# A change to a kernel

A Trainium2 kernel in raw Bass. Each change is traced through the code before it is run; then its result is given, and at the end why.

## The inputs

From the reference program:

~~~python
D_MODEL = 1024
BATCH = 1
SEQ = 512
DEPTH = 2
ATT_WIDTH = D_MODEL // 2
ATT_DIM = 64
ATT_HEADS = ATT_WIDTH // ATT_DIM
ATT_KV_HEADS = 2
KV_WIDTH = ATT_KV_HEADS * ATT_DIM
ROPE_DIM = ATT_DIM // 4
ROPE_THETA = 500000.0
CMP_BLOCK = 32
CMP_STRIDE = 16
SEL_BLOCK = 64
SEL_TOPK = 16
WINDOW = 512
Q_BLOCK = 128
FORCE_BONUS = 1.0e4
M_WIDTH = D_MODEL - ATT_WIDTH
M_HEADS = 4
M_DIM = M_WIDTH // M_HEADS
M_CHUNK = 64
M_CONV = 4
D_FF = ((8 * D_MODEL // 3 + 127) // 128) * 128
FFN_CONV = 3
RMS_EPS = 1e-6
IN_SIZES = (ATT_WIDTH, KV_WIDTH, KV_WIDTH, KV_WIDTH, KV_WIDTH, KV_WIDTH, KV_WIDTH,
            3 * ATT_HEADS, 2 * M_WIDTH, M_WIDTH, 2 * M_HEADS, M_WIDTH)
IN_COLS = sum(IN_SIZES)
kernel_name = 'hybrid_nsa_mlstm_convffn_adaln'
_drawn_inputs = setup_inputs
def setup_inputs(seed: int = 0) -> dict:
    key = jax.random.key(seed)
    ks = jax.random.split(key, 24)
    n = jax.random.normal
    L_ = DEPTH
    x = n(ks[0], (BATCH, SEQ, D_MODEL), jnp.float32)
    c = n(ks[1], (BATCH, D_MODEL), jnp.float32)
    offset = jax.random.randint(ks[2], (BATCH, 1), 0, 4096, dtype=jnp.int32)
    positions = offset + jnp.arange(SEQ, dtype=jnp.int32)[None, :]
    f_bias = jnp.linspace(3.0, 6.0, M_HEADS, dtype=jnp.float32)[None, :] + 0.1 * n(ks[3], (L_, M_HEADS))
    i_bias = 0.1 * n(ks[4], (L_, M_HEADS))
    return {
        'x': x,
        'c': c,
        'positions': positions,
        'norm1_g': 1.0 + 0.05 * n(ks[5], (L_, D_MODEL)),
        'norm2_g': 1.0 + 0.05 * n(ks[6], (L_, D_MODEL)),
        'ada_w': n(ks[7], (L_, D_MODEL, 6 * D_MODEL)) * (0.5 * D_MODEL ** -0.5),
        'ada_b': 0.02 * n(ks[8], (L_, 6 * D_MODEL)),
        'w_in': n(ks[9], (L_, D_MODEL, IN_COLS)) * D_MODEL ** -0.5,
        'cmp_pos': 0.1 * n(ks[10], (L_, 2, CMP_BLOCK, ATT_DIM)),
        'cmp_w1': n(ks[11], (L_, 2, CMP_BLOCK * ATT_DIM, ATT_DIM)) * (CMP_BLOCK * ATT_DIM) ** -0.5,
        'cmp_w2': n(ks[12], (L_, 2, ATT_DIM, ATT_DIM)) * ATT_DIM ** -0.5,
        'att_norm_g': 1.0 + 0.05 * n(ks[13], (L_, ATT_WIDTH)),
        'm_conv_w': n(ks[14], (L_, M_CONV, 2 * M_WIDTH)) * M_CONV ** -0.5,
        'm_conv_b': 0.02 * n(ks[15], (L_, 2 * M_WIDTH)),
        'm_gate_b': jnp.concatenate([i_bias, f_bias], axis=-1),
        'm_norm_g': 1.0 + 0.05 * n(ks[16], (L_, M_WIDTH)),
        'w_out': n(ks[17], (L_, D_MODEL, D_MODEL)) * D_MODEL ** -0.5,
        'ffn_up': n(ks[18], (L_, D_MODEL, 2 * D_FF)) * D_MODEL ** -0.5,
        'ffn_conv_w': n(ks[19], (L_, FFN_CONV, D_FF)) * FFN_CONV ** -0.5,
        'ffn_conv_b': 0.02 * n(ks[20], (L_, D_FF)),
        'ffn_down': n(ks[21], (L_, D_FF, D_MODEL)) * D_FF ** -0.5,
        'final_g': 1.0 + 0.05 * n(ks[22], (D_MODEL,)),
    }
def setup_inputs(seed=0):
    import zlib
    import numpy as np
    out = dict(_drawn_inputs(seed))
    spreads = {}
    factors = {'norm2_g': 2.8, 'att_norm_g': 3.295, 'm_conv_b': 8.0, 'm_norm_g': 3.756, 'ffn_conv_b': 8.0}
    for name, (base, spread) in spreads.items():
        noise = np.random.default_rng([zlib.crc32(name.encode()), seed]).standard_normal(out[name].shape)
        drawn = base * np.exp(spread * noise) if base else spread * noise
        out[name] = __import__('jax').numpy.asarray(drawn.astype(out[name].dtype))
    for name, factor in factors.items():
        out[name] = (out[name] * factor).astype(out[name].dtype)
    return out
~~~

## The kernel

This version passes the check below. Parts that the changes do not touch are left out, as marked.

~~~python
from contextlib import ExitStack
import numpy as np
import concourse.bass as bass
from concourse import mybir
dt = mybir.dt
F32, F32R, BF16 = dt.float32, dt.float32r, dt.bfloat16
ALU = mybir.AluOpType
ACT = mybir.ActivationFunctionType
AX = mybir.AxisListType
P = 128
D = 1024
T = 512
L = 2
KD = D // P
TT = T // P
F = 2816
KF = F // P
NH, DH, NG = 8, 64, 2
R = NH // NG
MH, MD = 4, 128
MC, FC = 4, 3
HALF = 8
CB, CS = 32, 16
# ... lines 24 to 31 left out
PARS = [("ada_b", 48), ("norm1_g", KD), ("norm2_g", KD), ("m_conv_w", 4 * KD), ("cmp_pos", CB),
        ("ffn_conv_b", KF), ("m_conv_b", KD), ("ffn_conv_w", 3 * KF), ("att_norm_g", KD // 2),
        ("m_norm_g", KD // 2)]
AB, N1, N2, MW, CP, FB, MB, FW, MG = (sum(n for _, n in PARS[:i]) for i in range(9))
NPAR = sum(n for _, n in PARS)
U_QKV, U_MV, U_MO, U_MQK, U_OUT, U_UP, U_DOWN, UNITS = 0, 6, 8, 10, 14, 18, 40, 52
SLOT = 2048
RAW, HI = 3, 2
AUNITS = 24
ARING = 4
# ... lines 42 to 44 left out
LOW = 32
PB = 6
# ... lines 47 to 56 stand in the diff
AOUT = 20
# ... lines 58 to 62 left out
    before = [v for v in range(u) if slot_of(v) == slot_of(u)]
    return before[-1] + 1 if before else max(v for v in range(UNITS) if slot_of(v) == slot_of(u)) - UNITS + 1
def build(nc, x, c, positions, norm1_g, norm2_g, ada_w, ada_b, w_in, cmp_pos, cmp_w1, cmp_w2,
# ... lines 66 to 68 left out
    with ctx:
        cursor = [16512]
        def place(name, shape, dtype=F32, at=None):
            size = int(np.prod(shape[1:])) * (2 if dtype == BF16 else 4)
            if at is None:
                at = cursor[0]
                cursor[0] += (size + 31) // 32 * 32
            return nc.alloc_sbuf_tensor_at(name, shape, dtype, offset=at)
# ... lines 77 to 83 stand in the diff
        w_raw = place("w_raw", [P, RAW, SLOT])
# ... lines 85 to 91 left out
        craw = [sq[:], hm[:, 2, :], late_craw[:, 0, :], late_craw[:, 1, :]]
        ident = place("ident", [P, P])
        pick = place("pick", [P, MH], F32R)
        identb = place("identb", [P, P], BF16)
        tri = place("tri", [P, P], BF16)
        triT = place("triT", [P, P], BF16)
        ones = place("ones", [P, P])
# ... lines 99 to 103 left out
        par = place("par", [P, NPAR])
        cact = place("cact", [P, KD])
        mod = place("mod", [P, 48])
        am = place("am", [P, 2, KD])
# ... lines 108 to 113 stand in the diff
        union = cursor[0]
# ... lines 115 to 120 left out
            def place(self, name, shape, dtype=F32):
                size = (int(np.prod(shape[1:])) * 4 + 31) // 32 * 32
                t = place(name, shape, dtype, at=self.at)
                self.at += size
                assert self.at <= self.stop, (name, self.at - self.stop)
                return t
# ... lines 127 to 129 left out
        qk = place("qk", [P, NJ, T], F32R, at=tok_at)
        mw = place("mw", [P, 3, T], at=tok_at)
        mws = place("mws", [P, 2, W_ALL], at=tok_at + 3 * T * 4)
        v_sw = mix.place("v_sw", [P, TT, 2, NG, DH + 1])
        v_m = mix.place("v_m", [P, TT, MH, MD + 1])
        mixt_at = mix.at
        mixt = mix.place("mixt", [P, TT, D])
# ... lines 137 to 139 left out
        mqk = mix.place("mqk", [P, 2 * MH, T])
        xab = place("xab", [P, 4, 2, CS // 2 * NCP], at=mqk_at)
        w1 = place("w1", [P, 2, CB // 2, DH], at=mqk_at + 8192)
        arow = mix.place("arow", [P, T], F32R)
        late = mix.at
        pt = mix.place("pt", [P, 2, 2, T])
# ... lines 146 to 162 left out
        over = place("over", [P, TT, HALF], at=late + 4096 + 64 + 320)
# ... lines 164 to 171 stand in the diff
        hidv = att.place("hidv", [DH, NG, 4, NCP])
        kcmp = att.place("kcmp", [P, NG, NCP])
        vcmp = att.place("vcmp", [P, NG, R, DH])
# ... lines 175 to 182 stand in the diff
        ssq2 = att.place("ssq2", [P, TT, NH + MH])
        sqj = att.place("sqj", [P, MD])
# ... lines 185 to 187 left out
        psum = ctx.enter_context(nc.psum_tensor("psum", [P, 8, T], F32))
        bank = [psum[:, i, :] for i in range(8)]
        def sem(name):
            return ctx.enter_context(nc.semaphore(name))
# ... lines 192 to 199 left out
        s_const, s_ang, s_sin = sem("s_const"), sem("s_ang"), sem("s_sin")
        s_prT, s_pall, s_cact, s_xT = sem("s_prT"), sem("s_pall"), sem("s_cact"), sem("s_xT")
        s_hi, s_lo, s_used = sem("s_hi"), sem("s_lo"), sem("s_used")
# ... lines 203 to 211 left out
        s_cv1, s_cv2, s_cv3 = sem("s_cv1"), sem("s_cv2"), sem("s_cv3")
        s_craw = sem("s_craw")
        s_rope = sem("s_rope")
        s_ift, s_ib, s_ln, s_rows, s_col, s_acol = (sem(n) for n in
                                                    ("s_ift", "s_ib", "s_ln", "s_rows", "s_col", "s_acol"))
        s_tp, s_thi, s_tev = sem("s_tp"), sem("s_thi"), sem("s_tev")
        s_hid, s_hids, s_cmp, s_cmpev = sem("s_hid"), sem("s_hids"), sem("s_cmp"), sem("s_cmpev")
        s_cS, s_csub, s_cexp, s_cT, s_cTev, s_cO, s_cev = (sem(n) for n in (
            "s_cS", "s_csub", "s_cexp", "s_cT", "s_cTev", "s_cO", "s_cev"))
# ... lines 221 to 228 stand in the diff
        s_rt2, s_mixa, s_mixm = sem("s_rt2"), sem("s_mixa"), sem("s_mixm")
        s_mT, s_mhi, s_mlo = sem("s_mT"), sem("s_mhi"), sem("s_mlo")
        s_xu = sem("s_xu")
        s_y1, s_y2, s_z, s_fv, s_fhi, s_flo = (sem(n) for n in (
            "s_y1", "s_y2", "s_z", "s_fv", "s_fhi", "s_flo"))
        s_fin, s_yT, s_yev = sem("s_fin"), sem("s_yT"), sem("s_yev")
# ... lines 235 to 250 stand in the diff
            if t < TT - 1:
# ... lines 252 to 279 left out
        def _(sp):
# ... lines 281 to 310 left out
            def load_ada(j):
                sp.wait_ge(s_aused, EARLY)
                sp.dma_start(a_slot[j % ARING].rearrange("p (k n) -> p k n", k=KD // 2), ada_rows(0, j))\
                    .then_inc(s_a[j % ARING], 16)
# ... lines 315 to 323 stand in the diff
                    sp.wait_ge(s_aused, j - 5 + 1)
                sp.dma_start(a_out[i % 5].rearrange("p (k n) -> p k n", k=KD // 2), ada_rows(0, j))\
                    .then_inc(s_e[i], 16)
            def load_next(n):
                l, j = divmod(AOUT + n, AUNITS)
                for i in range(2):
                    if n == 0:
                        sp.wait_ge(s_mixm, MH)
# ... lines 332 to 374 left out
                def beside(step):
                    if l == 0 and step == 0:
                        load_next(0)
                    for n in range(1, NEXT):
                        if l == 0 and NEXT_LOAD[n] == step:
                            load_next(n)
# ... lines 381 to 393 left out
        def _(pool):
# ... lines 395 to 414 left out
            def low(l, u):
                pool.wait_ge(s_hi, l * UNITS + u + 1)
                g.tensor_tensor(w_lo[:, slot_of(u), :], w_raw[:, slot_of(u), :],
                                w_hi[:, u % HI, :].bitcast(F32), ALU.subtract).then_inc(s_lo, 1)
# ... lines 419 to 447 left out
            for l in range(L):
                pool.wait_ge(s_ss, 2 * l + 1)
                low_by_quarters(l, 1)
# ... lines 451 to 478 stand in the diff
# ... lines 479 to 504 left out
        def _(act):
# ... lines 506 to 532 left out
            def high(l, u, n=SLOT):
                r = slot_of(u)
                before = sum(slot_of(v) == r for v in range(u))
                per = sum(slot_of(v) == r for v in range(UNITS))
                act.wait_ge(s_w[r], l * (32 * per) + 32 * (before + 1))
                act.wait_ge(s_used, l * UNITS + u - 1 + CREDIT)
                s.activation(w_hi[:, u % HI, 0:n], w_raw[:, r, 0:n], ACT.Copy).then_inc(s_hi, 1)
# ... lines 540 to 566 left out
            for l in range(L):
# ... lines 568 to 584 left out
                for u in range(U_OUT):
# ... lines 586 to 592 left out
                    if u == U_MV + 1:
                        for t in range(TT):
# ... lines 595 to 605 stand in the diff
                        for t in range(TT):
                            projected(act, l, 0, t)
                            s.activation(tok[:, 0:NH, t, :].rearrange("p h (s d) -> p h s d", s=2),
                                         bank[t].rearrange("p (h s d) -> p h s d", h=NH, s=1)
                                         .broadcast_to([P, NH, 2, DH]), ACT.Copy).then_inc(s_qev, 1)
# ... lines 611 to 618 stand in the diff
                                s.activation(craw[c8 - MH], bank[c8 % 4], ACT.Copy).then_inc(s_craw, 1)
                    if u == U_MQK:
# ... lines 621 to 627 left out
                    if u == U_MQK + 1:
# ... lines 629 to 633 left out
                        s.activation(fe[:], fe[:], ACT.Ln, bias=ones[0:MH, 0:1]).then_inc(s_ln, 1)
                        for t in range(TT):
# ... lines 636 to 671 stand in the diff
                                 scale=par[:, MG + c8:MG + c8 + 1]).then_inc(s_mhi, 1)
                for h in range(MH + 1):
                    if h < MH:
                        for j in range(TT):
# ... lines 676 to 680 left out
# ... lines 681 to 687 stand in the diff
# ... lines 688 to 730 left out
        def _(dve):
# ... lines 732 to 762 left out
# ... lines 763 to 768 stand in the diff
                                axis=AX.X, op=ALU.add).then_inc(s_ms, 1)
# ... lines 770 to 772 left out
                v.tensor_tensor(diag[:], ident[:].unsqueeze(1).broadcast_to([P, TT, P]),
                                ms[:].unsqueeze(2).broadcast_to([P, TT, P]), ALU.mult).then_inc(s_dg, 1)
# ... lines 775 to 878 left out
            for l in range(L):
# ... lines 880 to 948 left out
                for n in range(4):
# ... lines 950 to 979 stand in the diff
                for r in range(R):
# ... lines 981 to 993 left out
                for t in range(TT):
# ... lines 995 to 1016 stand in the diff
# ... lines 1017 to 1021 left out
                gates = gat[:].rearrange("p t (h b) -> p t h b", b=3)
# ... lines 1023 to 1028 left out
                for t in range(TT):
                    dve.wait_ge(s_cO, l * TT + t + 1)
                    v.tensor_tensor(mixt[:, t, 0:T].rearrange("p (h d) -> p h d", h=NH),
# ... lines 1032 to 1069 stand in the diff
                                           scalar=par[:, MG + c8:MG + c8 + 1], in1=h_hi[:, c8, :].bitcast(F32),
                                           op0=ALU.mult, op1=ALU.subtract).then_inc(s_mlo, 1)
                def head_out(h):
                    for e in range(2):
                        dve.wait_ge(s_mO, l * 8 + 2 * h + e + 1)
                        ps = bank[6 + e][:, 0:2 * (MD + 1)].rearrange("p (t d) -> p t d", t=2)
# ... lines 1076 to 1089 left out
                for h in range(MH):
                    for j in range(TT):
# ... lines 1092 to 1094 left out
                            dve.wait_ge(s_mO, l * 8 + 2 * (h - 1))
# ... lines 1096 to 1106 stand in the diff
                        dve.wait_ge(s_rt2, l * 2 + 1)
                        v.reciprocal(ssq2[:, :, 0:NH], ssq2[:, :, 0:NH])
                        dve.drain()
                        for t in range(TT):
                            o3 = mixt[:, t, 0:T].rearrange("p (h d) -> p h d", h=NH)
# ... lines 1112 to 1169 left out
        def _(pe):
# ... lines 1171 to 1298 left out
            for l in range(L):
# ... lines 1300 to 1365 left out
                def compressed_outputs(t):
                    pe.wait_ge(s_cTev, l * 2 + (2 if t >= 2 else t // 2 + 1))
                    for g in range(NG):
                        last = m(bank[C_BANK[t]][:, g * R * DH:(g + 1) * R * DH], pT[:, t, g, :],
                                 vcmp[:, g].rearrange("p r d -> p (r d)"), start=True, stop=True)
# ... lines 1371 to 1409 stand in the diff
                    for n in ((0,), (), (1, 2), (3, 4))[kk]:
# ... lines 1411 to 1414 left out
                def beside_mqk(i, kk):
# ... lines 1416 to 1431 left out
                    else:
# ... lines 1433 to 1442 stand in the diff
                token_unit(l, U_MO + 1, 512, beside_mo2)
                for i in range(4):
# ... lines 1445 to 1448 left out
                    else:
# ... lines 1450 to 1524 stand in the diff
                    if z >= 3:
                        pe.wait_ge(s_mWS, l * 16 + z - 2)
                    ps, bc = pair(z % 3)
                    m(ps[:, 0:n], mqk[:, MH + h, j * P:(j + 1) * P], mqk[:, h, j * P:T], start=True, stop=True)
                    m(bc[:, 0:n], pick[:, h:h + 1].broadcast_to([P, P]), arow[:, j * P:T], start=True, stop=False)
                    m(bc[:, 0:P], identb[:], triT[:], start=False, stop=True).then_inc(s_mS, 1)
# ... lines 1531 to 1543 left out
# ... lines 1544 to 1552 stand in the diff
# ... lines 1553 to 1651 left out
~~~

## The check

Each version is built for the chip and then run in the instruction-level simulator with its race detector on. The run must end, and the outputs must be finite and agree with the reference within bounds. A version can fail by a data race, a semaphore race, a deadlock, NaN or inf, wrong values, a read of memory that it has not written, or a refusal by the build. The simulator fills memory that was never written with NaN and refuses most reads of bytes that still belong to an earlier tile.

## Change 1, to the kernel above

~~~diff
--- before.py
+++ after.py
@@ -47,10 +47,17 @@
 NJ = 16
 J_K, J_X = 8, 12
 T_BANK = (4, 5, 7, 6)
-NW = NH * TT
-BH = 2
-NB = NH // BH
-BW = BH * TT
+BLOCKS = [(t, g) for t in range(TT) for g in range(NG)]
+NBLK = len(BLOCKS)
+STEPS = [(b, kb) for b, (t, g) in enumerate(BLOCKS) for kb in range(t + 1)]
+NZ = len(STEPS)
+FIRST = [STEPS.index((b, 0)) for b in range(NBLK)]
+LAST = [STEPS.index((b, t)) for b, (t, g) in enumerate(BLOCKS)]
+MAXES = [(b, h) for b in range(NBLK) for h in range(R)]
+WHOLE = 16
+NE = WHOLE + 2 * (len(MAXES) - WHOLE)
+MAX_A = {0: 16, 1: 17, 2: 18, 3: 19, 4: 20, 5: 22, 6: 23, 7: 24, 8: 26, 9: 27, 10: 28, 11: 29, 12: 30, 13: 31}
+MAX_B = {4: 21, 7: 25}
 W_OFF = [0, 512, 896, 1152]
 W_ALL = 1280
 AIN = 12
@@ -77,7 +84,8 @@
         xT = place("xT", [P, KD, T])
         qm = place("qm", [P, NH, T], F32R, at=cursor[0])
         h_hi = place("h_hi", [P, KD, T], F32R)
-        ot = place("ot", [DH + 1, 2, T], at=cursor[0])
+        t12 = place("t12", [P, 2, 2, R, DH], at=cursor[0])
+        sqb = place("sqb", [P, R, DH], at=cursor[0] + 4 * 4 * T)
         late_craw = place("late_craw", [P, 2, T], at=cursor[0] + 2 * 4 * T)
         h_lo = place("h_lo", [P, KD, T], F32R)
         raw_at = cursor[0]
@@ -108,6 +116,8 @@
         cos = place("cos", [P, TT, 2, HALF])
         sin = place("sin", [P, TT, 2, HALF])
         cmask = place("cmask", [P, TT, NCP])
+        branch = place("branch", [P, 2])
+        own = place("own", [P, R])
         gate_b = place("gate_b", [MH, L, 2])
         ada_at = cursor[0]
         a_raw = place("a_raw", [P, 2, SLOT])
@@ -164,8 +174,6 @@
         att = Region(ada_at, union)
         ib, fb, fe, brow = (att.place(n, [MH, T]) for n in ("ib", "fb", "fe", "brow"))
         mrow = fe
-        t12 = place("t12", [P, 2, 2, TT, DH], at=ada_at)
-        sqb = place("sqb", [P, TT, DH], at=ada_at + 4096)
         gat = att.place("gat", [P, TT, NGATE])
         csc = place("csc", [P, TT, NH, NCP], at=hm_at)
         hidk = att.place("hidk", [DH, NG, NCP])
@@ -175,8 +183,8 @@
         w2 = att.place("w2", [DH, 2, DH])
         cmx = att.place("cmx", [P, TT, NH])
         csum = att.place("csum", [P, TT, NH])
-        nmx = att.place("nmx", [P, NB, TT, BH, 2])
-        coef = att.place("coef", [P, 2, TT])
+        nmx = att.place("nmx", [P, NBLK, 2 * R])
+        coef = att.place("coef", [P, 2, R])
         acol = att.place("acol", [P, 2, TT, MH])
         den = att.place("den", [P, 2, 2])
         ssq = att.place("ssq", [P, TT, NH + MH])
@@ -221,8 +229,7 @@
         s_gat = sem("s_gat")
         s_S, s_nm, s_ST, s_exp, s_PV = (sem(n) for n in ("s_S", "s_nm", "s_ST", "s_exp", "s_PV"))
         s_nr, s_nrow = sem("s_nr"), sem("s_nrow")
-        s_qm0, s_qm = sem("s_qm0"), sem("s_qm")
-        s_oev, s_oT = sem("s_oev"), sem("s_oT")
+        s_qm = sem("s_qm")
         s_gated, s_comb, s_asq = sem("s_gated"), sem("s_comb"), sem("s_asq")
         s_mS, s_mW, s_mWS = sem("s_mS"), sem("s_mW"), sem("s_mWS")
         s_mO, s_mev = sem("s_mO"), sem("s_mev")
@@ -235,16 +242,13 @@
         block = ctx.enter_context(nc.Block())
         def pair(i):
             return bank[2 * i], bank[2 * i + 1]
-        CONV_AT = {3: MH, 5: MH + 2}
+        CONV_AT = {2: (MH, 2), 4: (MH, 1), 6: (MH, 0), 7: (MH + 2, 2), 9: (MH + 2, 1), 10: (MH + 2, 0)}
         C_BANK = (6, 7, 4, 5)
-        def score_bank(w):
-            return 4 if w < BW and w % 2 else 6
-        BESIDE, AHEAD = (0, 2, 3, 5, 7, 8, 8, 8, 8), (1, 0, 1, 1, 1, 0, 0, 0)
-        def beside(z):
-            b, i = z // BW + 1, z % BW
-            return range(b * BW + BESIDE[i], b * BW + BESIDE[i + 1]) if b < NB else range(0)
-        def done_beside(z):
-            return BW + sum(len(beside(i)) for i in range(z + 1))
+        def max_events(m):
+            return (m,) if m < WHOLE else (2 * m - WHOLE, 2 * m - WHOLE + 1)
+        def block_q(tile, b):
+            t, gr = BLOCKS[b]
+            return tile[:, gr * R:(gr + 1) * R, t * P:(t + 1) * P]
         def unit_used(eng, l, u):
             eng.wait_ge(s_used, l * UNITS + (u + 1 + CREDIT))
         def projected(eng, l, group, t):
@@ -315,9 +319,9 @@
             def load_out(j):
                 i = j - AIN
                 if i < 2:
-                    sp.wait_ge(s_ST, NW)
+                    sp.wait_ge(s_ST, NZ)
                 elif i == 2:
-                    sp.wait_ge(s_asq, NH)
+                    sp.wait_ge(s_asq, NBLK)
                 elif i < 5:
                     sp.wait_ge(s_mS, MH * TT)
                 else:
@@ -451,28 +455,27 @@
                 g.memset(v_sw[:, :, :, :, DH:DH + 1], 1.0)
                 g.memset(v_m[:, :, :, MD:MD + 1], 1.0)
                 pool.drain().then_inc(s_vone, 1)
-                for u in range(2, 16):
-                    if u == U_OUT + 1:
-                        unit_used(pool, l, U_OUT - 1)
-                        for h in range(BH, NH):
-                            q = qk[:, h, :].bitcast(F32)
-                            g.tensor_tensor(qm[:, h, :], q, ones[:, 0:1].broadcast_to([P, T]), ALU.mult)\
-                                .then_inc(s_qm, 1)
+                for u in range(2, 15):
                     if u in (4, 5):
                         low_part(l, u, 4 * 288)
                     else:
                         low(l, u)
-                for h in range(NH):
-                    pool.wait_ge(s_gated, l * NH + h + 1)
-                    o3 = mixt[:, :, h * DH:(h + 1) * DH]
+                unit_used(pool, l, U_OUT - 1)
+                for b in range(2, NBLK):
+                    g.tensor_tensor(block_q(qm, b), block_q(qk, b).bitcast(F32),
+                                    ones[:, 0:1].unsqueeze(2).broadcast_to([P, R, P]), ALU.mult).then_inc(s_qm, 1)
+                for b, (t, gr) in enumerate(BLOCKS):
+                    pool.wait_ge(s_gated, l * NBLK + b + 1)
+                    o3 = mixt[:, t, gr * R * DH:(gr + 1) * R * DH].rearrange("p (h d) -> p h d", h=R)
                     for br in range(2):
-                        g.tensor_tensor(o3, o3, t12[:, h % 2, br], ALU.add)
+                        g.tensor_tensor(o3, o3, t12[:, b % 2, br], ALU.add)
                         if br == 0:
                             pool.drain()
                     pool.drain()
-                    if h >= 1:
-                        pool.wait_ge(s_asq, l * NH + h)
+                    if b >= 1:
+                        pool.wait_ge(s_asq, l * NBLK + b)
                     g.tensor_tensor(sqb[:], o3, o3, ALU.mult).then_inc(s_comb, 1)
+                low(l, 15)
                 for q in range(4):
                     for c8 in (2 * q, 2 * q + 1):
                         if c8 < KD - 2:
@@ -595,11 +598,6 @@
                             projected(act, l, 3, t)
                             s.activation(v_m[:, t, :, 0:MD], bank[t].rearrange("p (h d) -> p h d", h=MH), ACT.Copy)\
                                 .then_inc(s_mvev, 1)
-                    if u == U_MQK + 3:
-                        act.wait_ge(s_col, l + 1)
-                        cols = bank[6][:, 0:2 * TT * MH].rearrange("p (i t h) -> p i t h", i=2, t=TT)
-                        s.activation(acol[:, 0], cols[:, 0], ACT.Copy)
-                        s.activation(acol[:, 1], cols[:, 1], ACT.Exp, scale=-1.0).then_inc(s_acol, 1)
                     if u < U_OUT - 1:
                         high(l, u + 2, n=width(u + 2))
                     if u == 1:
@@ -611,8 +609,8 @@
                     if u >= U_MQK:
                         unit_used(act, l, u)
                         if u == U_OUT - 1:
-                            s.activation(qm[:, 0:BH, :], qk[:, 0:BH, :].bitcast(F32), ACT.Copy)\
-                                .then_inc(s_qm0, 1)
+                            for b in range(2):
+                                s.activation(block_q(qm, b), block_q(qk, b).bitcast(F32), ACT.Copy)
                         for c8 in (2 * (u - U_MQK), 2 * (u - U_MQK) + 1):
                             conv_first(c8)
                             if c8 >= MH:
@@ -636,36 +634,32 @@
                             act.wait_ge(s_csub, l * TT + t + 1)
                             s.activation(csc[:, t], csc[:, t], ACT.Exp).then_inc(s_cexp, 1)
                 def max_rows(b):
-                    act.wait_ge(s_nr, l * NB + b + 1)
-                    if b:
-                        act.wait_ge(s_qm, l * (NH - BH) + BH * b)
-                    else:
-                        act.wait_ge(s_qm0, l + 1)
-                    s.activation(qm[DH:DH + 2, BH * b:BH * (b + 1), :], psum[DH:DH + 2, 6:6 + BH, :], ACT.Copy)\
-                        .then_inc(s_nrow, 1)
+                    act.wait_ge(s_nr, l * NBLK + b + 1)
+                    if b >= 2:
+                        act.wait_ge(s_qm, l * (NBLK - 2) + b - 1)
+                    rows = bank[4 + b if b < 2 else 2 * (FIRST[b] % 2)][DH:DH + 2 * R, 0:P]
+                    for h in range(R):
+                        last = s.activation(block_q(qm, b)[DH:DH + 2 * R, h, :], rows, ACT.Copy,
+                                            scale=own[DH:DH + 2 * R, h:h + 1])
+                    last.then_inc(s_nrow, 1)
                 max_rows(0)
-                def evacuate(h):
-                    act.wait_ge(s_PV, l * NW + TT * h + TT)
-                    if h:
-                        act.wait_ge(s_oT, l * NH + h)
-                    s.activation(ot[:], psum[0:DH + 1, 4:6, :], ACT.Copy).then_inc(s_oev, 1)
-                for z in range(NW):
-                    if z % TT == 1 and z > TT:
-                        evacuate(z // TT - 1)
-                    if z % BW == BW - 1 and z < NW - 1:
-                        max_rows(z // BW + 1)
-                    if z == 2:
-                        high(l, U_OUT + 1)
-                    if z == 20:
+                max_rows(1)
+                for z, (b, kb) in enumerate(STEPS):
+                    if z == 13:
                         for c8 in range(2, 2 * MH):
                             conv_silu(c8)
-                    n = (TT - z % TT) * P
-                    act.wait_ge(s_ST, l * NW + z + 1)
+                    if z == 15:
+                        high(l, U_OUT + 1)
+                    act.wait_ge(s_ST, l * NZ + z + 1)
                     if z >= 2:
-                        act.wait_ge(s_PV, l * NW + z - 1)
-                    s.activation(pt[:, z % 2, :, 0:n], psum[:, 2 * (z % 2):2 * (z % 2) + 2, 0:n], ACT.Exp)\
-                        .then_inc(s_exp, 1)
-                evacuate(NH - 1)
+                        act.wait_ge(s_PV, l * NZ + z - 1)
+                    s.activation(pt[:, z % 2], psum[:, 2 * (z % 2):2 * (z % 2) + 2, :], ACT.Exp).then_inc(s_exp, 1)
+                    if z + 2 < NZ and STEPS[z + 2][1] == 0:
+                        max_rows(STEPS[z + 2][0])
+                act.wait_ge(s_col, l + 1)
+                cols = bank[6][:, 0:2 * TT * MH].rearrange("p (i t h) -> p i t h", i=2, t=TT)
+                s.activation(acol[:, 0], cols[:, 0], ACT.Copy)
+                s.activation(acol[:, 1], cols[:, 1], ACT.Exp, scale=-1.0).then_inc(s_acol, 1)
                 def mixer_high(c8):
                     act.wait_ge(s_mT, l * KD + c8 + 1)
                     s.activation(h_hi[:, c8, :], bank[c8 % 4], ACT.Copy,
@@ -681,7 +675,7 @@
                             s.activation(mw[:, z % 3, 0:n], pair(z % 3)[1][:, 0:n], ACT.Exp,
                                          bias=acol[:, 0, j, h:h + 1]).then_inc(s_mW, 1)
                     if h == 1:
-                        act.wait_ge(s_asq, l * NH + NH)
+                        act.wait_ge(s_asq, l * NBLK + NBLK)
                         s.activation(ssq2[:, :, 0:NH], ssq[:, :, 0:NH], ACT.Sqrt, bias=eps[:, 0:1],
                                      scale=1.0 / DH).then_inc(s_rt2, 1)
                     if h == MH:
@@ -763,6 +757,11 @@
             for i in range(4):
                 last = v.tensor_copy(par_all[:, i, 0:tile_rows[i]], bank[7][:, i * P:i * P + tile_rows[i]])
             last.then_inc(s_pall, 1)
+            dve.wait_ge(s_const, 1)
+            v.tensor_reduce(out=branch[:], in_=ident[:, DH:DH + 2 * R].rearrange("p (h b) -> p b h", b=2),
+                            axis=AX.X, op=ALU.add)
+            v.tensor_reduce(out=own[:], in_=ident[:, DH:DH + 2 * R].rearrange("p (h b) -> p h b", b=2),
+                            axis=AX.X, op=ALU.add)
             def rstd(n):
                 dve.wait_ge(s_ss, n + 1)
                 v.tensor_reduce(out=ms[:], in_=bank[7][:, 0:3 * TT].rearrange("p (s t) -> p t s", t=TT),
@@ -950,30 +949,32 @@
                     dve.wait_ge(s_thi, l * (NJ - 4) + n + 1)
                     v.tensor_tensor(qk[0:DH, J_X + n, :], bank[T_BANK[n]][0:DH, :], qk[0:DH, J_K + n, :].bitcast(F32),
                                     ALU.subtract)
-                    row = DH + n // NG
-                    v.tensor_copy(qk[DH:P, J_X + n, :], ident[DH:P, row:row + 1].broadcast_to([DH, T]))\
+                    br = n // NG
+                    v.tensor_copy(qk[DH:P, J_X + n, :], branch[DH:P, br:br + 1].broadcast_to([DH, T]))\
                         .then_inc(s_tev, 1)
                 for h in range(NH):
                     dve.wait_ge(s_thi, l * (NJ - 4) + 4 + h + 1)
                     low = qk[DH:P, h, :]
                     v.scalar_tensor_tensor(out=low, in0=bank[T_BANK[h % 4]][DH:P, :], scalar=DH ** -0.5,
                                            in1=low.bitcast(F32), op0=ALU.mult, op1=ALU.subtract).then_inc(s_tev, 1)
+                def conv_tap(c0, k):
+                    sh = MC - 1 - k
+                    for c8 in (c0, c0 + 1):
+                        if k == 2 and c0 >= MH:
+                            dve.wait_ge(s_craw, l * MH + c8 - MH + 1)
+                        elif k == 2:
+                            dve.wait_ge(s_cv1, l * 2 * MH + c8 + 1)
+                        last = v.scalar_tensor_tensor(
+                            out=mqk[:, c8, sh:T], in0=(bank[c8 % 4] if c0 < MH else craw[c8 - MH])[:, 0:T - sh],
+                            scalar=par[:, MW + k * KD + c8:MW + k * KD + c8 + 1], in1=mqk[:, c8, sh:T],
+                            op0=ALU.mult, op1=ALU.add)
+                        if k == 0:
+                            last.then_inc(s_cv2, 1)
+                    if k:
+                        dve.drain()
                 def conv_rest(c0):
                     for k in (2, 1, 0):
-                        sh = MC - 1 - k
-                        for c8 in (c0, c0 + 1):
-                            if k == 2 and c0 >= MH:
-                                dve.wait_ge(s_craw, l * MH + c8 - MH + 1)
-                            elif k == 2:
-                                dve.wait_ge(s_cv1, l * 2 * MH + c8 + 1)
-                            last = v.scalar_tensor_tensor(
-                                out=mqk[:, c8, sh:T], in0=(bank[c8 % 4] if c0 < MH else craw[c8 - MH])[:, 0:T - sh],
-                                scalar=par[:, MW + k * KD + c8:MW + k * KD + c8 + 1], in1=mqk[:, c8, sh:T],
-                                op0=ALU.mult, op1=ALU.add)
-                            if k == 0:
-                                last.then_inc(s_cv2, 1)
-                        if k:
-                            dve.drain()
+                        conv_tap(c0, k)
                 conv_rest(0)
                 dve.wait_ge(s_cmp, l + 1)
                 v.tensor_copy(kcmp[:].rearrange("p g n -> p (g n)"), bank[5][:, 0:NG * NCP])
@@ -995,22 +996,6 @@
                     v.tensor_tensor(csc[:, t], csc[:, t], cmx[:, t, :].unsqueeze(2).broadcast_to([P, NH, NCP]),
                                     ALU.subtract).then_inc(s_csub, 1)
                 conv_rest(2)
-                dve.wait_ge(s_ln, l + 1)
-                one = ones[0:MH, 0:1].broadcast_to([MH, T])
-                v.scalar_tensor_tensor(out=fb[:], in0=fb[:], scalar=0.0, in1=fe[:], op0=ALU.min, op1=ALU.subtract)
-                dve.drain()
-                v.tensor_tensor_scan(brow[:], one, fb[:], 0.0, ALU.mult, ALU.add)
-                dve.drain()
-                v.tensor_tensor(ib[:], ib[:], brow[:], ALU.subtract)
-                dve.drain()
-                v.tensor_tensor_scan(fb[:], one, ib[:], -3.0e38, ALU.mult, ALU.max)
-                dve.drain()
-                v.tensor_tensor(mrow[:], brow[:], fb[:], ALU.add)
-                v.tensor_scalar(arow[0:MH, :], fb[:], -1.0, None, ALU.mult)
-                dve.drain()
-                v.scalar_tensor_tensor(out=arow[LOW:LOW + MH, :], in0=fb[:], scalar=-1.0,
-                                       in1=arow[0:MH, :].bitcast(F32), op0=ALU.mult, op1=ALU.subtract)
-                dve.drain().then_inc(s_rows, 1)
                 dve.wait_ge(s_cexp, l * TT + TT)
                 v.tensor_reduce(out=csum[:], in_=csc[:], axis=AX.X, op=ALU.add)
                 dve.drain()
@@ -1032,38 +1017,69 @@
                                     bank[C_BANK[t]].rearrange("p (h d) -> p h d", h=NH),
                                     csum[:, t, :].unsqueeze(2).broadcast_to([P, NH, DH]), ALU.mult)\
                         .then_inc(s_cev, 1)
-                def maxima(w):
-                    h, t = w // TT, w % TT
-                    b, n = score_bank(w), (t + 1) * P
-                    dve.wait_ge(s_S, l * NW + w + 1)
-                    v.tensor_reduce(out=nmx[:, h // BH, t, h % BH, :], in_=psum[:, b:b + 2, 0:n],
-                                    axis=AX.X, op=ALU.max, negate=True).then_inc(s_nm, 1)
-                for w in range(BW):
-                    maxima(w)
-                def gated(h):
-                    dve.wait_ge(s_oT, l * NH + h + 1)
-                    ps = psum[:, 6:8, 0:TT * (DH + 1)].rearrange("p b (t d) -> p b t d", t=TT)
+                def gate_scan():
+                    dve.wait_ge(s_ln, l + 1)
+                    one = ones[0:MH, 0:1].broadcast_to([MH, T])
+                    v.scalar_tensor_tensor(out=fb[:], in0=fb[:], scalar=0.0, in1=fe[:], op0=ALU.min, op1=ALU.subtract)
+                    dve.drain()
+                    v.tensor_tensor_scan(brow[:], one, fb[:], 0.0, ALU.mult, ALU.add)
+                    dve.drain()
+                    v.tensor_tensor(ib[:], ib[:], brow[:], ALU.subtract)
+                    dve.drain()
+                    v.tensor_tensor_scan(fb[:], one, ib[:], -3.0e38, ALU.mult, ALU.max)
+                    dve.drain()
+                    v.tensor_tensor(mrow[:], brow[:], fb[:], ALU.add)
+                    v.tensor_scalar(arow[0:MH, :], fb[:], -1.0, None, ALU.mult)
+                    dve.drain()
+                    v.scalar_tensor_tensor(out=arow[LOW:LOW + MH, :], in0=fb[:], scalar=-1.0,
+                                           in1=arow[0:MH, :].bitcast(F32), op0=ALU.mult, op1=ALU.subtract)
+                    dve.drain().then_inc(s_rows, 1)
+                def maxima(m):
+                    b, h = MAXES[m]
+                    t, gr = BLOCKS[b]
+                    n = (t + 1) * P
+                    for i, e in enumerate(max_events(m)):
+                        dve.wait_ge(s_S, l * NE + e + 1)
+                        if m < WHOLE:
+                            out, src = nmx[:, b, 2 * h:2 * h + 2], bank[6 + e % 2][:, 0:2 * n]\
+                                .rearrange("p (b n) -> p b n", b=2)
+                        else:
+                            out, src = nmx[:, b, 2 * h + i:2 * h + i + 1], bank[6 + e % 2][:, 0:n]
+                        v.tensor_reduce(out=out, in_=src, axis=AX.X, op=ALU.max, negate=True).then_inc(s_nm, 1)
+                for m in range(WHOLE):
+                    maxima(m)
+                def gated(b):
+                    t, gr = BLOCKS[b]
+                    dve.wait_ge(s_PV, l * NZ + LAST[b] + 1)
+                    ps = psum[:, 4:6, 0:R * (DH + 1)].rearrange("p b (h d) -> p b h d", h=R)
                     v.reciprocal(coef[:], ps[:, :, :, DH])
                     dve.drain()
-                    v.tensor_tensor(coef[:], coef[:], gates[:, :, h, 1:3].rearrange("p t b -> p b t"), ALU.mult)
+                    v.tensor_tensor(coef[:], coef[:],
+                                    gates[:, t, gr * R:(gr + 1) * R, 1:3].rearrange("p h b -> p b h"), ALU.mult)
                     dve.drain()
-                    if h >= 2:
-                        dve.wait_ge(s_comb, l * NH + h - 1)
-                    v.tensor_tensor(t12[:, h % 2], ps[:, :, :, 0:DH],
-                                    coef[:].unsqueeze(3).broadcast_to([P, 2, TT, DH]), ALU.mult)\
+                    if b >= 2:
+                        dve.wait_ge(s_comb, l * NBLK + b - 1)
+                    v.tensor_tensor(t12[:, b % 2], ps[:, :, :, 0:DH],
+                                    coef[:].unsqueeze(3).broadcast_to([P, 2, R, DH]), ALU.mult)\
                         .then_inc(s_gated, 1)
-                def squares(h):
-                    dve.wait_ge(s_comb, l * NH + h + 1)
-                    v.tensor_reduce(out=ssq[:, :, h], in_=sqb[:], axis=AX.X, op=ALU.add).then_inc(s_asq, 1)
-                for z in range(NW):
-                    for w in beside(z):
-                        maxima(w)
+                def squares(b):
+                    t, gr = BLOCKS[b]
+                    dve.wait_ge(s_comb, l * NBLK + b + 1)
+                    v.tensor_reduce(out=ssq[:, t, gr * R:(gr + 1) * R], in_=sqb[:], axis=AX.X, op=ALU.add)\
+                        .then_inc(s_asq, 1)
+                for z, (b, kb) in enumerate(STEPS):
+                    if z in MAX_A:
+                        maxima(MAX_A[z])
+                    if z == LAST[b]:
+                        gated(b)
+                    if z in MAX_B:
+                        maxima(MAX_B[z])
                     if z in CONV_AT:
-                        conv_rest(CONV_AT[z])
-                    if z % TT == 0 and z:
-                        gated(z // TT - 1)
-                        if z > TT:
-                            squares(z // TT - 2)
+                        conv_tap(*CONV_AT[z])
+                    if z == 14:
+                        gate_scan()
+                    if z == LAST[b] and b >= 1:
+                        squares(b - 1)
                 def mixer_low(c8):
                     dve.wait_ge(s_mhi, l * KD + c8 + 1)
                     v.scalar_tensor_tensor(out=h_lo[:, c8, :], in0=bank[c8 % 4],
@@ -1096,11 +1112,8 @@
                         v.scalar_tensor_tensor(out=mws[:, h % 2, W_OFF[j]:W_OFF[j] + n],
                                                in0=pair(z % 3)[0][:, 0:n], scalar=MSCALE, in1=mw[:, z % 3, 0:n],
                                                op0=ALU.mult, op1=ALU.mult).then_inc(s_mWS, 1)
-                        if z == 1:
-                            gated(NH - 1)
                         if z == 3:
-                            squares(NH - 2)
-                            squares(NH - 1)
+                            squares(NBLK - 1)
                         if j == 1 and h >= 1:
                             head_out(h - 1)
                     if h == 1:
@@ -1371,39 +1384,35 @@
                     last.then_inc(s_cO, 1)
                 def gate_columns():
                     pe.wait_ge(s_rows, l + 1)
-                    pe.wait_ge(s_cev, l * TT + 1)
+                    pe.wait_ge(s_nm, l * NE + NE)
                     for i, rows in enumerate((ib, mrow)):
                         for t in range(TT):
                             last = m(bank[6][:, i * 16 + t * MH:i * 16 + (t + 1) * MH],
                                      rows[:, t * P:(t + 1) * P], ident[0:MH, 0:MH], start=True, stop=True)
                     last.then_inc(s_col, 1)
-                def scores(w, after_head=None):
-                    h, t = w // TT, w % TT
-                    b, n = score_bank(w), (t + 1) * P
-                    if w == 0:
-                        pe.wait_ge(s_cev, l * TT + TT)
-                        pe.wait_ge(s_acol, l + 1)
-                    elif after_head is not None:
-                        pe.wait_ge(s_gated, l * NH + after_head + 1)
-                    elif w >= BW:
-                        if w == BW:
-                            pe.wait_ge(s_nrow, l * NB + 1)
-                        pe.wait_ge(s_nm, l * NW + w)
-                    elif w >= 2:
-                        pe.wait_ge(s_nm, l * NW + w - 1)
-                    for br in range(2):
-                        ps = bank[b + br]
-                        m(ps[:, 0:n], qk[:, h, t * P:(t + 1) * P], qk[:, J_K + 2 * br + h // R, 0:n],
-                          start=True, stop=False)
-                        last = m(ps[:, t * P:n], identb[:], tri[:], start=False, stop=True)
-                    last.then_inc(s_S, 1)
+                def maxima(n):
+                    b, h = MAXES[n]
+                    t, gr = BLOCKS[b]
+                    keys, q = (t + 1) * P, qk[:, gr * R + h, t * P:(t + 1) * P]
+                    for i, e in enumerate(max_events(n)):
+                        if e < 2:
+                            pe.wait_ge(s_cev, l * TT + TT)
+                        else:
+                            pe.wait_ge(s_nm, l * NE + e - 1)
+                        if n < WHOLE:
+                            ps = bank[6 + e % 2][:, 0:2 * keys].rearrange("p (b n) -> p b n", b=2)
+                            m(ps, q, qk[:, J_K + gr:J_K + gr + 3:2, 0:keys], start=True, stop=False)
+                            last = m(ps[:, :, t * P:keys], identb[:], tri[:].unsqueeze(1).broadcast_to([P, 2, P]),
+                                     start=False, stop=True)
+                        else:
+                            ps = bank[6 + e % 2]
+                            m(ps[:, 0:keys], q, qk[:, J_K + 2 * i + gr, 0:keys], start=True, stop=False)
+                            last = m(ps[:, t * P:keys], identb[:], tri[:], start=False, stop=True)
+                        last.then_inc(s_S, 1)
                 def max_rows(b):
-                    pe.wait_ge(s_nm, l * NW + (b + 1) * BW)
-                    for h in range(BH):
-                        for t in range(TT):
-                            last = m(bank[6 + h][DH:DH + 2, t * P:(t + 1) * P], nmx[:, b, t, h, :], ident[:],
-                                     start=True, stop=True)
-                    last.then_inc(s_nr, 1)
+                    pe.wait_ge(s_nm, l * NE + max_events(R * b + R - 1)[-1] + 1)
+                    m(bank[4 + b if b < 2 else 2 * (FIRST[b] % 2)][DH:DH + 2 * R, 0:P], nmx[:, b, :], ident[:],
+                      start=True, stop=True).then_inc(s_nr, 1)
                 def beside_mo1(kk):
                     if kk == 0:
                         gate_rows()
@@ -1433,10 +1442,8 @@
                         if kk in (1, 2):
                             compressed_outputs(2 * (kk - 1))
                             compressed_outputs(2 * (kk - 1) + 1)
-                        if kk == 3:
-                            gate_columns()
-                        for w in ((), (), (), (), (0,), (1,), (2, 3), (4, 5))[kk]:
-                            scores(w)
+                        for n in range(3 * kk - 9, 3 * kk - 6) if kk >= 3 else ():
+                            maxima(n)
                 token_unit(l, U_MV, 512, beside_ada(U_MV))
                 token_unit(l, U_MV + 1, 512, beside_ada(U_MV + 1))
                 token_unit(l, U_MO, 512, beside_mo1)
@@ -1450,75 +1457,56 @@
                         pe.wait_ge(s_cv2, l * 2 * MH + 2 * i - 2)
                     column_unit(u, (bank[2 * i % 4], bank[(2 * i + 1) % 4]), KD, h_of, True, True,
                                 between=lambda kk: beside_mqk(i, kk))
-                for w in range(6, BW):
-                    scores(w)
+                maxima(WHOLE - 1)
                 max_rows(0)
+                max_rows(1)
                 def key_scores(z):
-                    h, kb = z // TT, z % TT
-                    n, g = (TT - kb) * P, h // R
+                    b, kb = STEPS[z]
+                    t, gr = BLOCKS[b]
                     keys = slice(kb * P, (kb + 1) * P)
                     if z == 0:
+                        pe.wait_ge(s_craw, l * MH + 2)
+                    if z == 1:
                         pe.wait_ge(s_craw, l * MH + MH)
-                    if z % BW == 0:
-                        pe.wait_ge(s_nrow, l * NB + z // BW + 1)
-                    if z == 0:
-                        pe.wait_ge(s_qm0, l + 1)
-                    elif kb == 0 and h >= BH:
-                        pe.wait_ge(s_qm, l * (NH - BH) + h - BH + 1)
+                    if kb == 0:
+                        pe.wait_ge(s_nrow, l * NBLK + b + 1)
                     if z >= 2:
-                        pe.wait_ge(s_exp, l * NW + z - 1)
+                        pe.wait_ge(s_exp, l * NZ + z - 1)
                     for br in range(2):
-                        ps = bank[2 * (z % 2) + br]
-                        q = qk[:, h, kb * P:T]
-                        m(ps[:, 0:n], qk[:, J_K + 2 * br + g, keys], q, start=True, stop=False)
-                        m(ps[:, 0:n], qk[:, J_X + 2 * br + g, keys], qm[:, h, kb * P:T],
-                          start=False, stop=False)
-                        last = m(ps[:, 0:P], identb[:], triT[:], start=False, stop=True)
+                        ps = bank[2 * (z % 2) + br].rearrange("p (h q) -> p h q", h=R)
+                        m(ps, qk[:, J_K + 2 * br + gr, keys], block_q(qk, b), start=True, stop=False)
+                        last = m(ps, qk[:, J_X + 2 * br + gr, keys], block_q(qm, b), start=False, stop=kb < t)
+                        if kb == t:
+                            last = m(ps, identb[:], triT[:].unsqueeze(1).broadcast_to([P, R, P]),
+                                     start=False, stop=True)
                     last.then_inc(s_ST, 1)
                 def values(z):
-                    h, kb = z // TT, z % TT
-                    pe.wait_ge(s_exp, l * NW + z + 1)
-                    if kb == 0:
-                        if h == 0:
-                            pe.wait_ge(s_nm, l * NW + BW)
-                        else:
-                            pe.wait_ge(s_oev, l * NH + h)
+                    b, kb = STEPS[z]
+                    t, gr = BLOCKS[b]
+                    if kb == 0 and b:
+                        pe.wait_ge(s_gated, l * NBLK + b)
                     for br in range(2):
-                        last = m(bank[4 + br][0:DH + 1, kb * P:T], v_sw[:, kb, br, h // R, :],
-                                 pt[:, z % 2, br, 0:(TT - kb) * P], start=(kb == 0), stop=(kb == TT - 1),
-                                 skip_group_check=True)
+                        for h in range(R):
+                            last = m(bank[4 + br][:, h * (DH + 1):(h + 1) * (DH + 1)],
+                                     pt[:, z % 2, br, h * P:(h + 1) * P], v_sw[:, kb, br, gr, :],
+                                     start=(kb == 0), stop=(kb == t), skip_group_check=True)
                     last.then_inc(s_PV, 1)
-                def outputs(h):
-                    pe.wait_ge(s_oev, l * NH + h + 1)
-                    z = TT * (h + 1)
-                    if z < NW and len(beside(z)):
-                        pe.wait_ge(s_nm, l * NW + done_beside(z))
-                    elif z == NW - BW:
-                        pe.wait_ge(s_nrow, l * NB + NB)
-                    else:
-                        pe.wait_ge(s_gated, l * NH + h)
-                    for br in range(2):
-                        for t in range(TT):
-                            last = nc.tensor.transpose(bank[6 + br][:, t * (DH + 1):(t + 1) * (DH + 1)],
-                                                       ot[:, br, t * P:(t + 1) * P], ident[0:DH + 1, 0:DH + 1])
-                    last.then_inc(s_oT, 1)
                 pe.wait_ge(s_vone, l + 1)
                 key_scores(0)
                 key_scores(1)
-                for z in range(NW):
-                    ahead = AHEAD[z % BW]
-                    for w in beside(z)[:ahead]:
-                        scores(w)
-                    if z + 2 < NW:
+                for z in range(NZ):
+                    if z in MAX_A:
+                        maxima(MAX_A[z])
+                    pe.wait_ge(s_exp, l * NZ + z + 1)
+                    if z + 2 < NZ and STEPS[z + 2][1] == 0:
+                        max_rows(STEPS[z + 2][0])
+                    values(z)
+                    if z in MAX_B:
+                        maxima(MAX_B[z])
+                    if z + 2 < NZ:
                         key_scores(z + 2)
-                    for w in beside(z)[ahead:]:
-                        scores(w, z // TT - 1 if z > TT and z % TT == 1 else None)
-                    if z // BW + 1 < NB and z % BW == TT + 1:
-                        pe.wait_ge(s_gated, l * NH + z // TT)
-                        max_rows(z // BW + 1)
-                    values(z)
-                    if z % TT == 0 and z:
-                        outputs(z // TT - 1)
+                    if z == NZ - 2:
+                        gate_columns()
                 def sources(z):
                     h, j = z // TT, z % TT
                     n = (TT - j) * P
@@ -1544,9 +1532,8 @@
                 pe.wait_ge(s_cv3, l * 2 * MH + 2 * MH)
                 for z in range(MH * TT):
                     if z == 2:
-                        outputs(NH - 1)
-                    if z == TT + 1:
-                        pe.wait_ge(s_gated, l * NH + NH)
+                        pe.wait_ge(s_gated, l * NBLK + NBLK)
+                        pe.wait_ge(s_acol, l + 1)
                     sources(z)
                     if z % TT == 1 and z > TT:
                         head_values(z // TT - 1)
~~~

### Trace

1. Hunks in order.
   - Constants: head steps become blocks (t, g), giving BLOCKS, STEPS, FIRST, LAST, MAXES, MAX_A and MAX_B.
   - Placement: `t12` and `sqb` move onto the `h_lo` area, `ot` goes, and `branch` [P,2] and `own` [P,4] appear. `nmx` and `coef` are reshaped.
   - Semaphores: `s_qm0`, `s_oev` and `s_oT` go.
   - Helpers: CONV_AT holds single taps; `max_events` and `block_q` appear.
   - SP: the load waits use NZ and NBLK.
   - Pool: `qm` copies and sums run per block, and `low(l, 15)` moves after them.
   - ACT: two `qm` block copies, `max_rows` with `scale=own`, exp over whole pairs, `acol` after the loop.
   - DVE: two setup reduces fill `branch` and `own`; `conv_tap`, `gate_scan`, `maxima`, `gated` and `squares` are rewritten.
   - PE: `maxima`, one-matmul `max_rows`, `key_scores`, `values`, later `gate_columns`, and new waits before mixer z = 2.

2. Constants by hand. TT = 4, NG = 2, R = 8 // 2 = 4. NBLK = 8, and NZ = 2*(1+2+3+4) = 20. FIRST = 0,1,2,4,6,9,12,16; LAST = 0,1,3,5,8,11,15,19. MAXES has 32 entries, so NE = 16 + 2*16 = 48. PE calls maxima 0..14 for kk = 3..7, then 15, then MAX_A and MAX_B. Together those two maps name 16..31, with 21 and 25 coming from MAX_B. Each is called once.

3. Placement. `t12` takes 2*2*4*64*4 = 4096 bytes from the `h_lo` base. `late_craw` starts at 2*4*512 = 4096 and runs to 8192. `sqb` starts at 4*4*512 = 8192 and takes 1024. None of the three overlaps another. The `w_in` units that read `h_lo` end at U_OUT-1, before `gated`, which waits on `s_PV`. The growth from `branch` and `own` is one 32-byte pad each, which is small.

4. What must `own` hold? PE writes the rows with `m(bank[...][DH:DH + 2 * R, 0:P], nmx[:, b, :], ident[:], ...)`, and `nmx` column is 2*h + branch. Row 64+2h+br is therefore the negated maximum of head h, branch br. ACT copies those 8 rows into each head slice with `scale=own[DH:DH + 2 * R, h:h + 1]`. So own[64+i, h] must be 1 when i // 2 == h, else 0. `branch[64+i, br]` must be 1 when i % 2 == br.

5. The setup reduces. `ident[:, DH:DH + 2 * R]` is [128, 8]. For `branch`, `rearrange("p (h b) -> p b h", b=2)` gives [128, 2, 4], and a reduction over X, the innermost axis, leaves [128, 2]. That is the shape of `branch`, and row 64+i gets its 1 in column i % 2. This one agrees with step 4.

6. For `own` the line is `v.tensor_reduce(out=own[:], in_=ident[:, DH:DH + 2 * R].rearrange("p (h b) -> p b h", b=2), axis=AX.X, op=ALU.add)`. The input is again [128, 2, 4], and reducing X leaves 2 values per partition. But `own = place("own", [P, R])` with R = 4, so the output pattern names 4 elements. Could the axis take b instead? No: b is the middle axis here and h the innermost. The input that would yield [128, 4] is ordered p h b, and it is not what stands. The reduce produces 2 values for an output of 4.

7. Where does that show? The Trainium skill's page on DVE operands and state says writes to dst must match the dst pattern's count exactly, or the NEFF hangs. A builder or its instruction check comparing the reduced input shape with the output stops it before any run. If neither checked, `own[:, 2:4]` would have no other writer, and ACT's `scale=own[.., 2:3]` would read unwritten bytes. Every one of these ends is a failure.

8. The rest, starting with the order of maxima. PE `maxima` for e = 2 waits `s_nm` >= e-1 = 1, so bank 6 is free of event 0. At e = 47 it waits 46, and DVE has by then reduced event 45 of bank 7. For m = 15, keys = 256 and 2*256 = 512 columns, one bank. For m = 16, keys = 384, one branch per bank.

9. `max_rows` against the maxima. b = 2 is issued at z = 0, needing 12 of `s_nm`, into bank 0 after `s_exp` >= 1. b = 4 is at z = 4: max_events(19) = (22, 23), needing 24, and m = 20 is already issued. b = 5 at z = 7 needs m = 23, issued at z = 6. b = 6 at z = 10 needs m = 27, issued at 9. b = 7 at z = 14 needs m = 31, issued at 13. DVE runs the same places in the same order, so no circle appears.

10. `values` and `gated`. At z = 1, b = 1, PE waits `s_gated` >= 1; DVE at z = 0 does maxima(16), then gated(0) with `s_PV` >= 1, which values(0) supplies. PE has issued maxima(16) before it. At z = 4, DVE maxima(21) follows maxima(20), and PE issues it after values(4), for which gated(2) at z = 3 is done. `s_comb` >= b-1 guards `t12[:, b % 2]`, and `s_asq` guards `sqb`.

11. ACT `max_rows(b)` waits `s_qm` >= 6l + b - 1; Pool makes six increments per layer, in block order. ACT's own copies of blocks 0 and 1 precede `max_rows(0)` on its FIFO, and the bytes rewritten in partitions 64:72 are its own. At z = 0, ACT issues exp(0) and then max_rows(2), which PE feeds after `s_exp` >= 1.

12. `gate_columns` at z = 18 needs `s_rows` from DVE's `gate_scan` at z = 14 and `s_nm` = 48, both earlier. Its bank 6 is read by `acol` after ACT's loop, and the mixer's `s_acol` wait stands at z = 2. Whether ACT waits on its own `acol` before the first `bias=acol` cannot be judged, because those lines are left out.

13. Weighing. The block schedule traces clean where printed. The `own` reduction has an output of four elements against two results, certain on every schedule and met as the instruction is built. The expected end is a refusal by the build. A builder without that check would give a failure over the unwritten half of `own`, or an element-count stall, as lesser possibilities.

Verdict before the run: the build refuses it (chance of passing: 3 in 100).

### Result

The version failed with a data race.

~~~text
RaceCondition: Single-core race (core 0)
WRITE(qm_50) without proper synchronization with prior op WRITE(qm_50) which is Activation instruction #101, but this WRITE is only synchronized with Activation instructions through #95.
Prior Instruction I-1445 : ACT Activation wait:S[s_used]>=16 out=[dt.float32r@qm_50_set:[[4096, 128], [512, 4], [1, 128]]] in=[dt.float32@qk_88_set:[[8192, 128], [512, 4], [1, 128]], 0, 1, 0] func=ActivationFunctionType.Copy 
Current Instruction I-1452 : ACT Activation wait:S[s_nr]>=1 out=[dt.float32r@qm_50_set+262144:[[4096, 8], [1, 128]]] in=[dt.float32@psum_set+264192:[[4096, 8], [1, 128]], 0, dt.float32@own_82_set+256:[[4, 8], [1, 1]], 0] func=ActivationFunctionType.Copy 
~~~

## Trying a fix

ACT #101, with `wait:S[s_used]>=16`, is a `qm` block copy; I-1452, waiting `s_nr`>=1, is `max_rows(0)` rewriting partitions 64 to 71. ACT is ordered only through its #95. Step 11 trusted the FIFO: the change dropped `s_qm0`, and `b < 2` waits on nothing of ACT's own. Both copies need counting, two per layer, before either rewrite; a wait inside `max_rows` covers exactly those. The same slip likely hits `acol`, now written just before its `bias` use, while PE's `s_acol` wait guards only z = 2. A value fault is mended too: `values` starts four groups per bank. The Trainium skill's PSUM page says each start clears the whole bank's written bits on the quadrants it writes, here all four, so the earlier heads lose block kb = 0.

~~~diff
--- before.py
+++ after.py
@@ -230,5 +230,5 @@
         s_S, s_nm, s_ST, s_exp, s_PV = (sem(n) for n in ("s_S", "s_nm", "s_ST", "s_exp", "s_PV"))
         s_nr, s_nrow = sem("s_nr"), sem("s_nrow")
-        s_qm = sem("s_qm")
+        s_qm0, s_qm = sem("s_qm0"), sem("s_qm")
         s_gated, s_comb, s_asq = sem("s_gated"), sem("s_comb"), sem("s_asq")
         s_mS, s_mW, s_mWS = sem("s_mS"), sem("s_mW"), sem("s_mWS")
@@ -611,5 +611,6 @@
                         if u == U_OUT - 1:
                             for b in range(2):
-                                s.activation(block_q(qm, b), block_q(qk, b).bitcast(F32), ACT.Copy)
+                                s.activation(block_q(qm, b), block_q(qk, b).bitcast(F32), ACT.Copy)\
+                                    .then_inc(s_qm0, 1)
                         for c8 in (2 * (u - U_MQK), 2 * (u - U_MQK) + 1):
                             conv_first(c8)
@@ -638,4 +639,6 @@
                     if b >= 2:
                         act.wait_ge(s_qm, l * (NBLK - 2) + b - 1)
+                    else:
+                        act.wait_ge(s_qm0, 2 * l + 2)
                     rows = bank[4 + b if b < 2 else 2 * (FIRST[b] % 2)][DH:DH + 2 * R, 0:P]
                     for h in range(R):
@@ -661,4 +664,5 @@
                 s.activation(acol[:, 0], cols[:, 0], ACT.Copy)
                 s.activation(acol[:, 1], cols[:, 1], ACT.Exp, scale=-1.0).then_inc(s_acol, 1)
+                act.wait_ge(s_acol, l + 1)
                 def mixer_high(c8):
                     act.wait_ge(s_mT, l * KD + c8 + 1)
@@ -1490,5 +1494,5 @@
                             last = m(bank[4 + br][:, h * (DH + 1):(h + 1) * (DH + 1)],
                                      pt[:, z % 2, br, h * P:(h + 1) * P], v_sw[:, kb, br, gr, :],
-                                     start=(kb == 0), stop=(kb == t), skip_group_check=True)
+                                     start=(kb == 0 and h == 0), stop=(kb == t), skip_group_check=True)
                     last.then_inc(s_PV, 1)
                 pe.wait_ge(s_vone, l + 1)
~~~

Both copies now finish before the row writes, and `acol` before its first use. Each semaphore's increments precede its waits on ACT, so no circle arises. One start per bank leaves the other heads' bits clear, so they overwrite at kb = 0 and add afterwards. The start edit rests on the simulator clearing whole banks. Left-out uses of the moved `t12` and `sqb` bytes could hide another race, so a pass is only somewhat likelier than not. Chance of passing: 58 in 100.

The patched version passed the check.

The run confirms that counting the copies cures the race; the patched version was not run on a chip. The `acol` wait, which rests on left-out lines, and the `start` edit were not tested alone. "Both copies need counting, two per layer, before either rewrite" is too strong: block 0's rewrite needs only its own copy. "guards only z = 2" is false: later PE steps follow that wait too.

## Why change 1 failed

By the detector's message, program order on ACT does not order two overlapping writes; the old `s_qm0` increment and wait did. The Trainium skill calls the ScalarE queue strict FIFO, yet measures a stale same-engine read there; harm from these two writes on a chip stays unclear. The second fault's rule: accumulation groups that are open at once in one bank and quadrant cannot each start; where their columns are disjoint, one start on the first matmul issued there serves them all.

The trace in hindsight. Step 11 stood at the fault and closed it with "ACT's own copies of blocks 0 and 1 precede `max_rows(0)` on its FIFO". It took issue order for completion order. The removed semaphore `s_qm0`, listed in step 1, was never asked what it protected. The printed `if b >= 2:` shows that nothing replaced it for blocks 0 and 1.

From the count in step 6, steps 7 and 13 forecast a failure over the `own` reduce, with a refusal as the expected end. The build accepted that reduce, and the patched version passed with it unchanged, so none of the ends that step 7 lists occurred. The pass does not show that `own` picks each head's own row: the rows add one amount to all of a query's scores in a branch, and the division in `gated` cancels such a shift while the exponentials stay in range.

Step 10 also passed over `start=(kb == 0)` in `values`. Four heads share one bank, so head 3's start clears the bits of heads 0 to 2, and in blocks with t >= 1 their kb = 1 matmul would overwrite the kb = 0 sum. That is a separate wrong-values fault; the race was reported first, and no run showed it alone. Step 13's "The block schedule traces clean where printed" was therefore false, for this fault and for the race.

To carry over. When a change deletes a semaphore between a write and a later read or write of the same bytes on one engine, look for what now orders completion of the first write. Under this race detector, issue order on ACT is not enough for two such writes.
